# A change to a kernel

A Trainium2 kernel in raw Bass. Each change is traced through the code before it is run; then its result is given, and at the end why.

## The inputs

From the reference program:

~~~python
D_MODEL = 1024
BATCH = 1
SEQ = 512
DEPTH = 1
CHUNK = 64
N_HEADS = D_MODEL // 128
HEAD_DIM = 64
ATT_W = N_HEADS * HEAD_DIM
Q_BLOCK = 128
CONV_C = D_MODEL // 2
CONV_K = 31
PEER_HEADS = 8
PEER_DK = 128
PEER_DHALF = PEER_DK // 2
N_KEYS = 128
N_EXPERTS = N_KEYS * N_KEYS
PEER_TOPK = 16
PEER_BLOCK = 128
ALPHA = (2.0 * DEPTH) ** 0.25
BETA = (8.0 * DEPTH) ** -0.25
LN_EPS = 1e-5
SPLIT_SIZES = (ATT_W, ATT_W, ATT_W, N_HEADS, CONV_C, CONV_C, D_MODEL, D_MODEL)
IN_WIDTH = int(sum(SPLIT_SIZES))
kernel_name = "hybrid_fox_conformer_peer_block"
_drawn_inputs = setup_inputs
def setup_inputs(seed: int = 0) -> dict:
    key = jax.random.key(seed)
    ks = jax.random.split(key, 24)
    f32 = jnp.float32
    nrm = lambda k, shp: jax.random.normal(k, shp, f32)
    L, D = DEPTH, D_MODEL
    return {
        "x": nrm(ks[0], (BATCH, SEQ, D)),
        "c": nrm(ks[1], (BATCH, D)),
        "w_mod": nrm(ks[2], (L, D, 6 * D)) * (0.5 * D ** -0.5),
        "b_mod": nrm(ks[3], (L, 6 * D)) * 0.02,
        "w_in": nrm(ks[4], (L, D, IN_WIDTH)) * D ** -0.5,
        "b_f": jax.random.uniform(ks[5], (L, N_HEADS), f32, 1.0, 5.0),
        "conv_w": nrm(ks[6], (L, CONV_K, CONV_C)) * CONV_K ** -0.5,
        "conv_b": nrm(ks[7], (L, CONV_C)) * 0.02,
        "conv_ln_g": 1.0 + 0.02 * nrm(ks[8], (L, CONV_C)),
        "conv_ln_b": 0.02 * nrm(ks[9], (L, CONV_C)),
        "w_attn_out": nrm(ks[10], (L, ATT_W, D)) * (ATT_W ** -0.5 * BETA),
        "w_conv_out": nrm(ks[11], (L, CONV_C, D)) * (CONV_C ** -0.5 * BETA),
        "w_out": nrm(ks[12], (L, D, D)) * (D ** -0.5 * BETA),
        "ln1_g": 1.0 + 0.02 * nrm(ks[13], (L, D)),
        "ln1_b": 0.02 * nrm(ks[14], (L, D)),
        "peer_wq": nrm(ks[15], (L, D, PEER_HEADS * PEER_DK)) * D ** -0.5,
        "peer_sub_keys": nrm(ks[16], (L, 2, N_KEYS, PEER_DHALF)) * PEER_DHALF ** -0.5,
        "peer_u": nrm(ks[17], (L, N_EXPERTS, D)) * D ** -0.5,
        "peer_v": nrm(ks[18], (L, N_EXPERTS, D)) * BETA,
        "ln2_g": 1.0 + 0.02 * nrm(ks[19], (L, D)),
        "ln2_b": 0.02 * nrm(ks[20], (L, D)),
    }
def setup_inputs(seed=0):
    import zlib
    import numpy as np
    out = dict(_drawn_inputs(seed))
    spreads = {}
    factors = {'conv_b': 3.061, 'conv_ln_g': 3.967, 'conv_ln_b': 4.261, 'ln2_g': 2.835, 'ln2_b': 2.949}
    for name, (base, spread) in spreads.items():
        noise = np.random.default_rng([zlib.crc32(name.encode()), seed]).standard_normal(out[name].shape)
        drawn = base * np.exp(spread * noise) if base else spread * noise
        out[name] = __import__('jax').numpy.asarray(drawn.astype(out[name].dtype))
    for name, factor in factors.items():
        out[name] = (out[name] * factor).astype(out[name].dtype)
    return out
~~~

## The kernel

This version passes the check below. Parts that the changes do not touch are left out, as marked.

~~~python
from contextlib import ExitStack
import concourse.bass as bass
from concourse import mybir
F32 = mybir.dt.float32
F32R = mybir.dt.float32r
I32 = mybir.dt.int32
U32 = mybir.dt.uint32
ALU = mybir.AluOpType
ACT = mybir.ActivationFunctionType
AX = mybir.AxisListType.X
P = 128
D = 1024
T = 512
KD = D // P
TT = T // P
HEADS = 8
DH = 64
# ... lines 18 to 23 left out
NK = 128
# ... lines 25 to 29 left out
HALF = D // 2
Q0, K0, F0, V0, C0, G0 = 0, 4, 8, 9, 13, 21
Y0, O0, W0, NBLK = 37, 45, 53, 61
RAW = 4
SPL = 3
STREAM = [("mod", 0), ("mod", 8), ("mod", 1), ("mod", 9), ("w", 0), ("mod", 2), ("w", 1), ("mod", 10), ("w", 2)]
# ... lines 36 to 43 left out
NCAND = sum(na * nb for _, na, nb in RECTS)
CH = NK
GR = 8
TD = TT - 1
TN = TD * P
TB = 32
NTB = TN // TB
TOK = 4
WIDE = 8
NBT = P // TOK
NG = CH // GR
# ... lines 55 to 71 stand in the diff
        base = (nc.sbuf_base + 31) // 32 * 32
        def sb(name, shape, dt, kb):
            return nc.alloc_sbuf_tensor_at(name, shape, dt, offset=base + int(kb * KB))
        def sem(name):
            return ctx.enter_context(nc.semaphore(name))
        bank = [ctx.enter_context(nc.psum_tensor(f"bank{i}", [P, 512], F32)) for i in range(8)]
        act_hi = sb("act_hi", [P, KD, T], F32R, 0)
        act_lo = sb("act_lo", [P, KD, T], F32R, 16)
        raw = sb("raw", [P, RAW, D], F32, 32)
        whi = sb("whi", [P, SPL, D], F32R, 48)
        wlo = sb("wlo", [P, SPL, D], F32R, 60)
        whi0 = sb("whi0", [P, D], F32R, 141)
        wlo0 = sb("wlo0", [P, D], F32R, 145)
        xres = sb("xres", [P, TT, D], F32, 72)
# ... lines 86 to 95 left out
        rows1 = sb("rows1", [P, 3, D], F32, 120)
# ... lines 97 to 100 left out
        xn = sb("xn", [P, TT, D], F32, 149)
# ... lines 102 to 104 left out
        cs = sb("cs", [P, D], F32, 197)
# ... lines 106 to 108 left out
        gelz = sb("gelz", [P, PS, TN], F32, 88)
        x2s = sb("x2s", [P, D], F32, 100)
        sc2 = sb("sc2", [P, 2 * PH, NK], F32, 112)
        stage = sb("stage", [P, 2, NK, TB], F32, 120)
        eq = sb("eq", [P, 2, TOPK, NCAND], F32, 192)
# ... lines 114 to 136 stand in the diff
        def small(name, shape, dt):
            n = 4
            for s in shape[1:]:
                n *= s
# ... lines 141 to 143 left out
        ident = small("ident", [P, P], F32)
# ... lines 145 to 155 left out
        idxN = small("idxN", [P, SLOTS], I32)
        idxT = small("idxT", [P, P], I32)
        own_g = small("own_g", [P, SLOTS], F32)
        own_a = small("own_a", [P, SLOTS], F32)
        assert cur[0] <= nc.sbuf_usable_end - base, cur[0]
# ... lines 161 to 168 left out
        sel = sb("sel", [P, 2, PH, TOPK], F32, 109.5)
        gsum = sb("gsum", [P, 2, PH], F32, 110.5)
        selI = sb("selI", [P, 2, P], I32, 111)
        cand = sb("cand", [P, PH, NCAND], F32, 184)
# ... lines 173 to 179 stand in the diff
        c_in = sem("c_in")
        raw_in = [sem(f"raw_in{i}") for i in range(RAW)]
        raw_free = sem("raw_free")
# ... lines 183 to 257 left out
        gel_out = [sem(f"gel_out{i}") for i in range(2)]
        back_in = [sem(f"back_in{i}") for i in range(3)]
        ug_in = [sem(f"ug_in{i}") for i in range(RING)]
        dot_r = sem("dot_r")
        own_gel = sem("own_gel")
        own_w = sem("own_w")
        wT_mm = sem("wT_mm")
        wz_r = sem("wz_r")
        vg_in = [sem(f"vg_in{i}") for i in range(RING)]
        quad_mm = sem("quad_mm")
        u_in = [sem(f"u_in{i}") for i in range(RAW)]
# ... lines 269 to 271 left out
        u_mm = sem("u_mm")
        gel_r = sem("gel_r")
        w_mul = sem("w_mul")
        w_hi = sem("w_hi")
        w_lo = sem("w_lo")
        v_in = [sem(f"v_in{i}") for i in range(VR)]
# ... lines 278 to 282 left out
        pv_add = sem("pv_add")
# ... lines 284 to 286 left out
        class Chain:
            def __init__(self, eng, s):
                self.eng, self.s, self.n = eng, s, 0
            def link(self, ins):
                self.n += 1
                ins.then_inc(self.s, 1)
                self.eng.wait_ge(self.s, self.n)
        def need(eng, s, value):
            if value > 0:
                eng.wait_ge(s, value)
        def v_slot(n, last):
            if last and 8 <= n < 12:
                return vhi2[:, n - 8, :], vlo2[:, n - 8, :]
            return vhi[:, n % VR, :], vlo[:, n % VR, :]
        def v_before(n, last):
            if last and n >= 8:
                return n - 8 if n >= 12 else None
            return n - VR
# ... lines 305 to 311 stand in the diff
        by_act = [n for n in TILES if n not in by_dve]
        def z_wait(pe, n):
            last = [m for m in TILES if m < n and z_bank[m] == z_bank[n]]
# ... lines 315 to 323 left out
        S_AT = (0, PRE_S, 2 * PRE_S, 3 * PRE_S + PRE_L)
        def on_pool(c):
            return any(c - c0 - 2 in SEARCHING for c0 in S_AT)
        def low_before(c):
            theirs = sum(on_pool(i) for i in range(c))
# ... lines 329 to 331 left out
        def _(sp):
            sp.dma_start(cs[:], cb.broadcast_to([P, D])).then_inc(c_in, 16)
            for s in range(RAW):
                sp.dma_start(raw[:, s, :], w_modt[STREAM[s][1]]).then_inc(raw_in[s], 16)
                sp.dma_start(xres[:, s, :], x[s * P:(s + 1) * P, :]).then_inc(x_in[s], 16)
            for dst, src in ((bmod[:], b_modc), (bf[:], b_fc), (convw[:], conv_wc), (convv[:], conv_vec)):
                sp.dma_start(dst, src).then_inc(small_in, 16)
            def stream(s):
                kind, n = STREAM[s]
                if s >= RAW:
                    sp.wait_ge(raw_free, s - RAW + 1)
                sp.dma_start(raw[:, s % RAW, :], w_modt[n] if kind == "mod" else wblk[n]).then_inc(raw_in[s % RAW], 16)
            s_f = AT_STREAM[("w", C0 + 2)]
            for s in range(RAW, s_f):
                stream(s)
            sp.wait_ge(f_ready, 1)
            for h in range(HEADS):
                sp.dma_start(qa[DH:DH + 1, h, :], frow[h:h + 1, 0, :]).then_inc(aug_in, 16)
                sp.dma_start(ka[DH + 1:DH + 2, h, :], frow[h:h + 1, 1, :]).then_inc(aug_in, 16)
            for s in range(s_f, len(STREAM)):
                stream(s)
            sp.wait_ge(const_r, 2)
            for side in range(2):
                sp.dma_start(keys[side * DH:(side + 1) * DH, side * NK:(side + 1) * NK],
                             keys_t[side]).then_inc(small_in, 16)
            def load_u(c):
                vector, pool_own = low_before(c - RAW + 1)
                need(sp, u_lo, vector)
# ... lines 360 to 366 stand in the diff
            sp.wait_ge(raw_free, len(STREAM))
# ... lines 368 to 420 stand in the diff
            for k in range(GR):
                load_v(NG - 1, k, 1)
            for i, t in enumerate((TD, 0, 1)):
                sp.wait_ge(y_p, i + 1)
                r = (t + 1) % TT * P
                sp.dma_start(out[r:r + P, :], xfin[:, t, :]).then_inc(y_out, 16)
            for half in range(2):
                sp.wait_ge(y_r, half + 1)
                cut = slice(half * HALF, (half + 1) * HALF)
                sp.dma_start(out[TD * P:TT * P, cut], xfin[:, TD - 1, cut]).then_inc(y_out, 16)
            sp.wait_ge(y_out, 16 * (TT + 1))
        @block.gpsimd
        def _(pool):
            ch = Chain(pool, pch)
            ch.link(nc.gpsimd.memset(ident[:], 0.0))
            ch.link(nc.gpsimd.affine_select(out=ident[:], in_=ident[:], compare_op=ALU.not_equal, fill=1.0,
# ... lines 437 to 461 left out
            for i in range(2):
                pool.dma_start(rows1[:, 1 + i, :], rows[i:i + 1].broadcast_to([P, D])).then_inc(row_in, 16)
# ... lines 464 to 482 left out
            def low_u(c):
                pool.wait_ge(u_hi, c + 1)
                nc.gpsimd.tensor_tensor(wlo[:, c % SPL, :], raw[:, c % RAW, :], whi[:, c % SPL, :].bitcast(F32),
                                        ALU.subtract).then_inc(u_lo_pool, 1)
# ... lines 487 to 509 left out
            for n in range(P):
                tok = n % 4 * QUAD + n // 4
                if n < RING:
                    pool.wait_ge(dot_r, SLOTS - RING + n + 1)
# ... lines 514 to 519 left out
            for i, t in enumerate((TD, 0, 1)):
                pool.wait_ge(xa_r, 6 + i + 1)
                nc.gpsimd.tensor_tensor(xfin[:, t, :], acc[:, t, :], rows2[:, 2, :], ALU.add).then_inc(y_p, 1)
        @block.scalar
        def _(act):
            ch = Chain(act, ach)
            def hi(n):
                s = AT_STREAM[("w", n)]
                act.wait_ge(raw_in[s % RAW], 16 * (s // RAW + 1))
                need(act, blk_mm, n - SPL + 1 if n > SPL else 0)
                nc.scalar.activation(w_parts(n)[0][:, :], raw[:, s % RAW, :], ACT.Copy).then_inc(blk_hi, 1)
# ... lines 531 to 533 left out
            def modulated(sh, sc, first, biased):
                for kd in range(KD):
                    act.wait_ge(mod_r, biased + (kd if first == 0 else 0) + 1)
                    act.wait_ge(xT_mm, first + kd + 1)
# ... lines 538 to 540 left out
                    act.wait_ge(u_raw, first + kd + 1)
# ... lines 542 to 556 left out
            for n in range(G0):
                if n > 1:
                    hi(n + 2)
                if n < F0:
                    act.wait_ge(blk_mm, n + 1)
                    dst = qa if n < K0 else ka
                    for r in range(2):
                        ins = nc.scalar.activation(dst[0:DH, 2 * (n % 4) + r, :],
                                                   bank[z_bank[n]][r * DH:(r + 1) * DH, :], ACT.Copy,
                                                   scale=DH ** -0.5 if n < K0 else 1.0)
                    ins.then_inc(z_act, 1)
# ... lines 568 to 650 left out
            for half in range(2):
                root(3 + half, slice(2 * half, 2 * half + 2))
# ... lines 653 to 656 left out
            for n in range(W0, NBLK):
# ... lines 658 to 661 left out
                if n == W0:
                    act.wait_ge(xs_mm, 1)
                    for half in range(2):
                        nc.scalar.activation(x2s[:, half * HALF:(half + 1) * HALF], bank[2 + half][:, :],
                                             ACT.Copy).then_inc(xs_r, 1)
            def part_u(c):
                act.wait_ge(u_in[c % RAW], 16 * (c // RAW + 1))
                need(act, u_mm, c - SPL + 1)
                nc.scalar.activation(whi[:, c % SPL, :], raw[:, c % RAW, :], ACT.Copy).then_inc(u_hi, 1)
# ... lines 671 to 677 stand in the diff
                if c:
                    gelu(c - 1)
                if c + 2 < CH:
                    part_u(c + 2)
            def gates(t, b):
                n = NBT * (t - 1) + b
                blk, t0 = n // (TB // TOK), b % (TB // TOK) * TOK
# ... lines 685 to 691 left out
                if t0 == TB - TOK:
                    act.wait_ge(gt_sb, n + 1)
                    act.dma_start(gates_dram[blk], stage[:, s]).then_inc(stage_out[s], 16)
# ... lines 695 to 707 stand in the diff
            selecting(0, 0)
            c0 = PRE_S
            for t in range(1, TT):
                selecting(t, c0)
                c0 += PRE_S
                if t > 1:
                    laying(t - 1, c0)
                    c0 += PRE_L
            laying(TT - 1, c0)
            def part_w(c, k):
                act.wait_ge(w_mul, c + 1)
                nc.scalar.activation(eh[:, k, :], wf[:, k % 2, :], ACT.Copy).then_inc(w_hi, 1)
            def part_v(g, n, last=False):
                act.wait_ge(v_in[n % VR], 16 * (4 * g + n // VR + 1))
                before = v_before(n, last)
                if before is not None:
                    need(act, v_mm, 16 * g + before + 1)
# ... lines 725 to 731 stand in the diff
                if j >= 4:
# ... lines 733 to 747 stand in the diff
                    elif not last:
                        part_v(g + 1, k - 5)
                    if k and not last:
                        part_w(GR * g + GR + k - 1, k - 1)
            for k in range(4, GR - 1):
                part_w(k, k)
            for g in range(NG):
                group(g, g == NG - 1)
            for i, t in enumerate((TD, 0, 1, 2)):
                root(5 + i, slice(t, t + 1))
                if i < 3:
                    act.wait_ge(scale_r, 5 + i)
                    nc.scalar.activation(acc[:, t, :], acc[:, t, :], ACT.Copy,
                                         scale=sq[:, 2, t:t + 1]).then_inc(xa_r, 1)
        @block.vector
        def _(dve):
# ... lines 764 to 766 left out
            def until(n):
                while done[0] <= AT_STREAM[("w", n)]:
                    entry()
            def entry():
                s = done[0]
                kind, n = STREAM[s]
                dve.wait_ge(raw_in[s % RAW], 16 * (s // RAW + 1))
                if kind == "mod":
# ... lines 775 to 985 left out
            def gate_bank(t, half):
                cut = slice(half * HALF, (half + 1) * HALF)
# ... lines 988 to 992 left out
            def plus_x(t, half):
                cut = slice(half * HALF, (half + 1) * HALF)
# ... lines 995 to 1041 left out
            def low_u(c):
                if on_pool(c):
                    return
                dve.wait_ge(u_hi, c + 1)
                nc.vector.tensor_tensor(wlo[:, c % SPL, :], raw[:, c % RAW, :],
                                        whi[:, c % SPL, :].bitcast(F32), ALU.subtract).then_inc(u_lo, 1)
            def dot(j):
                dve.wait_ge(ug_in[j % RING], 16 * (j // RING + 1))
                nc.vector.scalar_tensor_tensor(out=ring[:, j % RING, :], in0=ring[:, j % RING, :], scalar=1.0,
                                               in1=x2s[:], op0=ALU.mult, op1=ALU.mult,
                                               accum_out=own_a[:, j:j + 1]).then_inc(dot_r, 1)
            dots = iter(range(SLOTS))
# ... lines 1054 to 1077 left out
            def select(t, c0):
                split = [0]
                def ahead():
                    if split[0] < PRE_S:
                        low_u(c0 + split[0] + 2)
                        for _ in range(DOT_S[split[0]] if t else 0):
                            dot(next(dots))
                        split[0] += 1
                ahead()
                dve.wait_ge(sc_mm, t + 1)
                best([bank[4 + h // 2][:, (h % 2) * 256 + s * NK:(h % 2) * 256 + (s + 1) * NK] for h, s in both],
                     [sv[:, h, s, :] for h, s in both], [si[:, h, s, :] for h, s in both],
                     [sc2[:, 2 * h + s, :] for h, s in both], ahead, sc_read)
                link(nc.vector.tensor_copy(sif[:], si[:]))
                link(nc.vector.tensor_scalar(sif[:, :, 0, :], sif[:, :, 0, :], float(NK), None, ALU.mult))
                for src, dst in ((sv, cand), (sif, ecand)):
                    off = 0
                    for a, na, nb in RECTS:
                        shape = [P, PH, na, nb]
                        last = nc.vector.tensor_tensor(
                            dst[:, :, off:off + na * nb].rearrange("p h (a b) -> p h a b", b=nb),
                            src[:, :, 0, a:a + na].unsqueeze(3).broadcast_to(shape),
# ... lines 1100 to 1110 stand in the diff
                nc.vector.tensor_tensor(cv[:], cv[:], gsum[:, 1, :].unsqueeze(2).broadcast_to([P, PH, TOPK]),
                                        ALU.subtract).then_inc(gate_sub, 1)
                def compare(h):
                    shape = [P, TOPK, NCAND]
                    nc.vector.tensor_tensor(eq[:, h % 2], posf[:, h, :].unsqueeze(2).broadcast_to(shape),
                                            iota[:, 0:NCAND].unsqueeze(1).broadcast_to(shape),
                                            ALU.is_equal).then_inc(eq_r, 1)
                def numbered(h):
                    dve.wait_ge(eq_r, 8 * t + (h + 1))
                    nc.vector.tensor_tensor(eq[:, h % 2], eq[:, h % 2],
                                            ecand[:, h, :].unsqueeze(1).broadcast_to([P, TOPK, NCAND]),
# ... lines 1122 to 1125 left out
                for h in heads:
                    ahead()
# ... lines 1128 to 1156 left out
            def one_hots(t, o):
                shape = [P, WIDE, NK]
                n = P // WIDE * (t - 1) + o
                need(dve, gt_mm, 2 * n - 2)
                row = one[o % 2]
                part = slice(o * WIDE, (o + 1) * WIDE)
                keys_of = iota[:].unsqueeze(1).broadcast_to(shape)
                link(nc.vector.tensor_tensor(row[:, 1], selT[:, 0, part].unsqueeze(2).broadcast_to(shape), keys_of,
                                             ALU.is_equal))
                nc.vector.tensor_tensor(row[:, 0], selT[:, 1, part].unsqueeze(2).broadcast_to(shape), keys_of,
                                        ALU.is_equal)
                nc.vector.tensor_tensor(row[:, 1], row[:, 1], selT[:, 2, part].unsqueeze(2).broadcast_to(shape),
                                        ALU.mult).then_inc(one_r, 1)
            def laying(t, c0):
                one_hots(t, 0)
# ... lines 1172 to 1179 stand in the diff
            transposed(0)
            dve.wait_ge(xs_r, 2)
            c0 = PRE_S
            for t in range(1, TT):
                select(t, c0)
                c0 += PRE_S
                if t > 1:
                    laying(t - 1, c0)
                    c0 += PRE_L
# ... lines 1189 to 1203 stand in the diff
                                        ALU.subtract).then_inc(w_lo, 1)
            def low_v(g, n, last=False):
                dve.wait_ge(v_hi, 16 * g + n + 1)
                hi_slot, lo_slot = v_slot(n, last)
                nc.vector.tensor_tensor(lo_slot, vraw[:, n % VR, :], hi_slot.bitcast(F32),
                                        ALU.subtract).then_inc(v_lo, 1)
            def wait_sum(g, half, t):
                if t < TD - 1 or (g == NG - 1 and half == 1):
                    dve.wait_ge(pv_mm, 2 * (TD - 1) * g + (TD - 1) * half + t + 1)
                else:
                    dve.wait_ge(v_mm, 16 * g + GR * half + GR)
            def add(g, half, first):
                for t in range(TD):
# ... lines 1217 to 1223 stand in the diff
                        nc.vector.tensor_tensor(dst, dst, src, ALU.add).then_inc(pv_add, 1)
            def residual(t, half):
                cut = slice(half * HALF, (half + 1) * HALF)
                dve.wait_ge(pv_add, 2 * TD * (NG - 1))
                link(nc.vector.tensor_tensor(acc[:, t, cut], acc[:, t, cut], rows2[:, 0, cut], ALU.mult))
                return nc.vector.scalar_tensor_tensor(out=xfin[:, t, cut], in0=xfin[:, t, cut], scalar=ALPHA,
                                                      in1=acc[:, t, cut], op0=ALU.mult, op1=ALU.add)
# ... lines 1231 to 1237 stand in the diff
                dve.wait_ge(pv_add, 2 * TD * (NG - 1) + TD * half + t + 1)
                link(nc.vector.tensor_tensor(xfin[:, t, cut], xfin[:, t, cut], acc[:, t, cut], ALU.add))
                return bn(xfin, t, half)
            def own_rows(half):
                cut = slice(half * HALF, (half + 1) * HALF)
                link(nc.vector.tensor_tensor(acc[:, TD, cut], bank[6 + half][:, :], rows2[:, 0, cut], ALU.mult))
                link(nc.vector.scalar_tensor_tensor(out=xfin[:, TD, cut], in0=xfin[:, TD, cut], scalar=ALPHA,
                                                    in1=acc[:, TD, cut], op0=ALU.mult, op1=ALU.add))
                return bn(xfin, TD, half)
            def group(g, first=False, last=False):
                for k in range(GR):
                    if k == 0:
                        if first is not True:
                            add(g - 1, 1, first == "second")
                            low_w(g, GR - 2)
                        weigh(g, GR - 1)
                        low_w(g, GR - 1)
                    if last and k == 0:
                        dve.wait_ge(w_mul, CH)
                        diagonals(dg2, 40)
                    if last and k == 3:
                        gate_row(rows2[:, 0, :], 0, 2)
                        dve.wait_ge(x1_in, 32)
                        dve.wait_ge(g_row, 2)
                    if last and k > 2:
                        if k < 3 + TD:
                            link(residual(k - 3, 0))
# ... lines 1265 to 1275 stand in the diff
                else:
                    add(g, 0, first is True)
                for k in range(GR):
                    if k + 11 < 16:
                        low_v(g, k + 11, last)
                    elif not last:
                        low_v(g + 1, k - 5)
                    if k and not last:
# ... lines 1284 to 1301 stand in the diff
                        if t > 1:
                            link(residual(t, 1))
                    dve.wait_ge(quad_mm, QUAD)
# ... lines 1305 to 1313 stand in the diff
                if j >= 4:
                    weigh(0, j - 4)
                    low_w(0, j - 4)
                if j >= 5:
                    low_v(0, j - 5)
            for k in range(4, GR - 1):
                weigh(0, k)
                low_w(0, k)
            for g in range(NG):
                group(g, (True, "second", False)[min(g, 2)], g == NG - 1)
            dve.wait_ge(fin_in, 32)
            for t in range(TD):
                last_gated(t, 1)
                scales(last_sum(t, 1), 6 + t, shift=t < TD - 1, ts=slice(t, t + 1),
                       meanwhile=lambda: centred(acc, xfin, rows2, t))
            for half in range(2):
                finished(xfin, acc, rows2, TD - 1, slice(half * HALF, (half + 1) * HALF)).then_inc(y_r, 1)
        @block.tensor
        def _(pe):
            mm = nc.tensor.matmul
            def three(o, wh, wl, mh, ml, start, stop):
                mm(o, wh, mh, start=start, stop=False)
                mm(o, wh, ml, start=False, stop=False)
                return mm(o, wl, mh, start=False, stop=stop)
# ... lines 1338 to 1441 left out
            def branch_block(n, j, src_hi, src_lo, first):
                low_ready(n)
                for r in range(2):
                    for k in range(AT):
                        pe.wait_ge(part_lo, first + k + 1)
# ... lines 1447 to 1500 left out
            def first_product(c, kds=range(KD)):
                if kds[0] == 0:
                    if on_pool(c):
                        pe.wait_ge(u_lo_pool, low_before(c + 1)[1])
                    else:
                        pe.wait_ge(u_lo, low_before(c + 1)[0])
                    need(pe, gel_r, c - 1)
                for kd in kds:
                    w = slice(kd * P, (kd + 1) * P)
                    last = three(bank[c % 2][:, 0:TN], whi[:, c % SPL, w], wlo[:, c % SPL, w],
                                 act_hi[:, kd, P:T], act_lo[:, kd, P:T], kd == 0, kd == KD - 1)
                if kds[-1] == KD - 1:
                    last.then_inc(u_mm, 1)
# ... lines 1514 to 1519 left out
            def sel_T(t):
                pe.wait_ge(sel_r, t + 1)
                pe.wait_ge(xs_r, 2)
                need(pe, selT_sb, t)
                need(pe, gt_sb, NBT * (t - 1))
                for r in range(2):
                    if t or r == 0:
                        last = nc.tensor.transpose(bank[2][:, r * P:(r + 1) * P],
                                                   sel[:, r, :, :].rearrange("p h k -> p (h k)"), ident[:])
                last.then_inc(selT_mm, 1)
            def token_gates(t, b):
                n = NBT * (t - 1) + b
                pe.wait_ge(one_r, n // 2 + 1)
                need(pe, gt_sb, n - 1)
# ... lines 1534 to 1541 left out
            def selecting(t, c0):
                for j in range(PRE_S):
                    first_product(c0 + j)
                    if j == PRE_S // 2 and t + 1 < TT:
                        retrieval_scores(t + 1)
# ... lines 1547 to 1553 stand in the diff
            c0 = PRE_S
            for t in range(1, TT):
                selecting(t, c0)
                c0 += PRE_S
                if t > 1:
                    laying(t - 1, c0)
# ... lines 1560 to 1579 stand in the diff
                last.then_inc(v_mm, 1)
# ... lines 1581 to 1586 stand in the diff
                for half in range(2):
                    for j in range(4):
                        last = mm(bank[6 + half][j * QUAD:(j + 1) * QUAD, :], wz[:, j * QUAD + i, :],
                                  ring[:, (4 * i + j) % RING, half * HALF:(half + 1) * HALF],
# ... lines 1591 to 1613 stand in the diff
            g = NG - 1
            pe.wait_ge(g_row, 2)
            for t in range(TD):
                c = slice(t * P, (t + 1) * P)
                pe.wait_ge(pv_add, 2 * TD * (g - 1) + TD + t + 1)
                for k in range(GR):
# ... lines 1620 to 1626 stand in the diff
    import concourse.bacc as _bacc
    from concourse import mybir as _mybir
    from concourse.bass_utils import run_bass_kernel_spmd as _run
    a = {k: np.asarray(v) for k, v in inputs.items()}
    def tiles(w):
        return w.reshape(KD, P, -1, P).transpose(2, 1, 0, 3).reshape(-1, P, D)
    def branch(w):
        return w.reshape(AT, P, 4, 2, P).transpose(2, 1, 3, 0, 4).reshape(4, P, D)
# ... lines 1635 to 1638 left out
    wv = w_in[:, o[2]:o[3]].reshape(4, 2, P, AW).transpose(0, 2, 1, 3).reshape(4, P, D)
    pairs = np.stack([tiles(w_in[:, ca:cbc]), tiles(w_in[:, cbc:gates])], 1).reshape(2 * CT, P, D)
    branches = np.concatenate([branch(a["w_attn_out"][0]), branch(a["w_conv_out"][0])])
    w_out = a["w_out"][0].reshape(4, 2, P, 2, HALF).transpose(3, 0, 2, 1, 4).reshape(8, P, D)
# ... lines 1643 to 1645 left out
    arrays = {
# ... lines 1647 to 1649 left out
        "w_modt": a["w_mod"][0].T.reshape(MODT, P, D),
# ... lines 1651 to 1670 left out
~~~

## The check

Each version is built for the chip and then run in the instruction-level simulator with its race detector on. The run must end, and the outputs must be finite and agree with the reference within bounds. A version can fail by a data race, a semaphore race, a deadlock, NaN or inf, wrong values, a read of memory that it has not written, or a refusal by the build. The simulator fills memory that was never written with NaN and refuses most reads of bytes that still belong to an earlier tile. The race detector takes semaphore waits and drains, with what follows from them, as order. Queue order serves between TensorE's matmuls and transposes, except in the row-tile case below; on another engine it does not order a compute instruction's write after an earlier compute instruction's read, whatever the distance. It also counts as data races, when nothing orders them, two engines on one PSUM bank and 32-partition quadrant, reads included; two matmuls from different row tiles of one tiling mode into one bank and quadrant; and two Pool instructions in which different Q7 cores both read or both write the same 16 partitions, the cores being counted from each operand's start partition. A wait on an engine's compute instruction covers its earlier compute instructions. Most reads of SBUF or PSUM bytes last written under another tensor's name are refused, padding included.

## Change 1, to the kernel above

~~~diff
--- before.py
+++ after.py
@@ -55,17 +55,20 @@
 SLOTS = PH * TOPK
 RING = 8
 QUAD = 32
-PRE_S, PRE_L, FILL = 18, 16, 8
-assert TT * PRE_S + TD * PRE_L + FILL == CH
+PRE_S, PRE_L, FILL = 14, 8, 8
+SPILL = TT * PRE_S + TD * PRE_L
+BESIDE = (CH - SPILL) // GR
+PRE = SPILL + FILL
 PS = 8
 VR = 4
-DOT_S = (0,) * 6 + (1, 1, 0, 0) + (2, 2, 2, 2, 2, 2, 1, 1)
-DOT_G = 8
-DOT_GROUPS = 3
-SEARCHING = (0, 1, 2, 3, 4, 5, 8, 9)
-W_GROUP = DOT_GROUPS
+DOT_S = (0,) * 8 + (1, 0, 1, 0, 1, 1)
+DOT_F = (2, 2, 2, 2, 1, 1, 1, 1)
+DOT_G = 2
+SEARCHING = (0, 1, 2, 3, 4, 5, 7)
+W_GROUP = BESIDE - 2
 V_GROUP = W_GROUP + 1
-assert len(DOT_S) == PRE_S and TD * (sum(DOT_S) + PRE_L) + FILL + DOT_G * DOT_GROUPS == SLOTS
+assert len(DOT_S) == PRE_S and len(DOT_F) == FILL
+assert TD * (sum(DOT_S) + PRE_L) + sum(DOT_F) + DOT_G * GR * V_GROUP == SLOTS
 def build(nc, x, cb, b_modc, w_modt, wblk, b_fc, conv_wc, conv_vec, keys_t, u_t, u_tab, v_tab, rows, out):
     with ExitStack() as ctx:
         KB = 1024
@@ -114,23 +117,23 @@
         selT = sb("selT", [P, 3, P], F32, 199)
         one = [sb(f"one{i}", [P, 2, WIDE, NK], F32, kb) for i, kb in enumerate((184, 112))]
         ring = sb("ring", [P, RING, D], F32, 152)
-        acc = sb("acc", [P, TT, D], F32, 0)
-        wz = sb("wz", [P, P, QUAD], F32, 12)
-        wT = sb("wT", [P, P], F32, 28)
+        acc = sb("acc", [P, TT, D], F32, 184)
+        gring = sb("gring", [P, 2, NTB, 4, TB], F32, 72)
+        wf = sb("wf", [P, 2, TN], F32, 84)
+        vhi = sb("vhi", [P, VR, HALF], F32R, 104)
+        vlo = sb("vlo", [P, VR, HALF], F32R, 112)
+        eh = sb("eh", [P, GR, TN], F32R, 120)
+        el = sb("el", [P, GR, TN], F32R, 132)
+        vraw = sb("vraw", [P, VR, HALF], F32, 144)
+        eye = sb("eye", [P, QUAD, QUAD], F32, 0)
+        gback = sb("gback", [P, 3, 2, TN], F32, 4)
+        wT = sb("wT", [P, P], F32, 13)
+        wz = sb("wz", [P, P, QUAD], F32, 16)
         xfin = sb("xfin", [P, TT, D], F32, 32)
         rows2 = sb("rows2", [P, 3, D], F32, 48)
         dg2 = sb("dg2", [P, KD, P], F32, 60)
         vhi2 = sb("vhi2", [P, VR, HALF], F32R, 64)
-        gring = sb("gring", [P, 2, NTB, 4, TB], F32, 72)
-        wf = sb("wf", [P, 2, TN], F32, 84)
         vlo2 = sb("vlo2", [P, VR, HALF], F32R, 88)
-        eye = sb("eye", [P, QUAD, QUAD], F32, 96)
-        vlo = sb("vlo", [P, VR, HALF], F32R, 112)
-        eh = sb("eh", [P, GR, TN], F32R, 120)
-        el = sb("el", [P, GR, TN], F32R, 132)
-        vraw = sb("vraw", [P, VR, HALF], F32, 144)
-        vhi = sb("vhi", [P, VR, HALF], F32R, 184)
-        gback = sb("gback", [P, 3, 2, TN], F32, 192)
         outg = sb("outg", [P, TT, D], F32, 149)
         dg1 = sb("dg1", [P, KD, P], F32, 189)
         cur = [201 * KB]
@@ -173,7 +176,7 @@
         cand2 = sb("cand2", [P, PH, NCAND], F32, 186)
         ecand = sb("ecand", [P, PH, NCAND], F32, 188)
         gates_dram = nc.dram_tensor("gates_by_key", [NTB, P, NK, TB], F32, kind="Internal").ap()
-        gel_dram = nc.dram_tensor("gelu_ahead", [CH // 4, P, 4, TN], F32, kind="Internal").ap()
+        gel_dram = nc.dram_tensor("gelu_ahead", [SPILL // 4, P, 4, TN], F32, kind="Internal").ap()
         x1_dram = nc.dram_tensor("x_after_first", [TT, P, D], F32, kind="Internal").ap()
         small_in = sem("small_in")
         x_in = [sem(f"x_in{t}") for t in range(TT)]
@@ -305,7 +308,12 @@
         def w_parts(n):
             return (whi0, wlo0) if n == 0 else (whi[:, n % SPL, :], wlo[:, n % SPL, :])
         Y_BANK = (0, 2, 6, 4)
-        PV_BANK = ((2, 3, 4), (0, 1, 5))
+        def pv_bank(g, half, t):
+            if half == 0:
+                return bank[2 + t]
+            return bank[(5, 6, 7)[t] if g < V_GROUP else (0, 1, 5)[t]]
+        def chunk(n):
+            return (n + SPILL) % CH
         TILES = list(range(V0)) + list(range(C0, Y0))
         z_bank = {n: (n % 3 if n < V0 else (n - C0) % 4 if n < G0 else (n - G0) % 3) for n in TILES}
         by_dve = [n for n in TILES if n == F0 or (C0 <= n < G0 and (n - C0) % 2 == 0)]
@@ -360,7 +368,7 @@
                 need(sp, u_lo_pool, pool_own)
                 sp.dma_start(raw[:, c % RAW, :], u_t[c]).then_inc(u_in[c % RAW], 16)
             def load_v(g, k, half):
-                n, c = half * GR + k, GR * g + k
+                n, c = half * GR + k, chunk(GR * g + k)
                 need(sp, v_lo, 16 * g + n - VR + 1)
                 src = v_half[c, half]
                 sp.dma_start(vraw[:, n % VR, :], src).then_inc(v_in[n % VR], 16)
@@ -368,53 +376,58 @@
             def store_gel(m):
                 sp.wait_ge(gel_r, 4 * m + 4)
                 sp.dma_start(gel_dram[m], gelz[:, m % 2 * 4:m % 2 * 4 + 4, :]).then_inc(gel_out[m % 2], 16)
-            for c in range(CH):
+            for c in range(PRE):
                 load_u(c)
-                if c % 4 == 3 and c > 3:
+                if c % 4 == 3 and 0 < c // 4 <= SPILL // 4:
                     store_gel(c // 4 - 1)
             def load_g(q):
                 need(sp, w_mul, 4 * q - 4)
-                sp.dma_start(gring[:, q % 2], gates_dram[:, :, 4 * q:4 * q + 4, :].rearrange("b p i t -> p b i t")
+                c = chunk(4 * q)
+                sp.dma_start(gring[:, q % 2], gates_dram[:, :, c:c + 4, :].rearrange("b p i t -> p b i t")
                              ).then_inc(g_in[q % 2], 16)
             def load_back(pr):
-                m = pr // 2
-                need(sp, w_mul, 2 * pr - 4)
+                m = chunk(2 * pr) // 4
+                sp.wait_ge(u_mm, CH)
+                sp.wait_ge(w_mul, 2 * pr - 4)
                 sp.wait_ge(gel_out[m % 2], 16 * (m // 2 + 1))
                 sp.dma_start(gback[:, pr % 3], gel_dram[m, :, 2 * (pr % 2):2 * (pr % 2) + 2, :]
                              ).then_inc(back_in[pr % 3], 16)
             for i in range(2):
                 sp.wait_ge(stage_out[i], 16 * (NTB // 2))
-            for i in range(3):
-                load_back(i)
             for i in range(2):
                 load_g(i)
             for k in range(VR):
                 load_v(0, k, 0)
-            store_gel(CH // 4 - 1)
-            def group(g):
+            for c in range(PRE, PRE + RAW):
+                load_u(c)
+            def first_half(g):
                 for k in range(GR):
                     if g > 0 or k >= VR:
                         load_v(g, k, 0)
-                    pr = (GR * g + k) // 2 - 1
-                    if k % 2 == 0 and 3 <= pr + 3 < CH // 2 and pr >= 0:
-                        load_back(pr + 3)
-                    if k % 4 == 0 and pr > 0 and pr // 2 + 2 < CH // 4:
-                        load_g(pr // 2 + 2)
+                    pr = (GR * g + k) // 2 + 2
+                    if k % 2 == 0 and BESIDE * GR // 2 <= pr < CH // 2:
+                        load_back(pr)
+                    q = (GR * g + k) // 4 + 1
+                    if k % 4 == 0 and 2 <= q < CH // 4:
+                        load_g(q)
+            def second_half(g):
+                c = PRE + RAW + GR * g
+                for j in range(3):
+                    if c + j < CH:
+                        load_u(c + j)
                 for k in range(GR):
                     load_v(g, k, 1)
+                    if k + 3 < GR and c + k + 3 < CH:
+                        load_u(c + k + 3)
             for g in range(NG - 2):
-                group(g)
+                first_half(g)
+                second_half(g)
             sp.wait_ge(x1_out, 16)
             sp.dma_start(xfin[:, 0:TD, :], x1_dram[1:TT].rearrange("t p d -> p t d")).then_inc(x1_in, 16)
             sp.dma_start(xfin[:, TD, :], x1_dram[0]).then_inc(x1_in, 16)
-            group(NG - 2)
-            for k in range(GR):
-                load_v(NG - 1, k, 0)
-                pr = (CH - GR + k) // 2 - 1
-                if k % 2 == 0 and pr + 3 < CH // 2:
-                    load_back(pr + 3)
-                if k == 0:
-                    load_g(CH // 4 - 1)
+            first_half(NG - 2)
+            second_half(NG - 2)
+            first_half(NG - 1)
             sp.wait_ge(w_mul, CH)
             for i in range(2):
                 sp.dma_start(rows2[:, 1 + i, :], rows[2 + i:3 + i].broadcast_to([P, D])).then_inc(fin_in, 16)
@@ -671,7 +684,9 @@
             def gelu(c):
                 m = c // 4
                 act.wait_ge(u_mm, c + 1)
-                if c % 4 == 0 and m > 1:
+                if c >= PRE:
+                    act.wait_ge(w_mul, c - PRE + 1)
+                elif c % 4 == 0 and m > 1:
                     act.wait_ge(gel_out[m % 2], 16 * (m // 2))
                 nc.scalar.activation(gelz[:, c % PS, :], bank[c % 2][:, 0:TN], ACT.Gelu_apprx_tanh).then_inc(gel_r, 1)
             def ahead(c):
@@ -695,13 +710,13 @@
             def selecting(t, c0):
                 for j in range(PRE_S):
                     ahead(c0 + j)
-                    if j == 12:
+                    if j == 9:
                         act.wait_ge(gate_sub, t + 1)
                         nc.scalar.activation(sel[:, 1, :, :], cv[:], ACT.Exp).then_inc(gate_exp, 1)
             def laying(t, c0):
                 for b in range(NBT):
-                    if b % 2 == 0:
-                        ahead(c0 + b // 2)
+                    if b % 4 == 0:
+                        ahead(c0 + b // 4)
                     gates(t, b)
             part_u(0)
             part_u(1)
@@ -725,7 +740,7 @@
                 hi_slot, _ = v_slot(n, last)
                 nc.scalar.activation(hi_slot, vraw[:, n % VR, :], ACT.Copy).then_inc(v_hi, 1)
             for j in range(FILL):
-                ahead(CH - FILL + j)
+                ahead(SPILL + j)
                 if j == 4:
                     for i in range(2):
                         act.wait_ge(stage_out[i], 16 * (NTB // 2))
@@ -733,15 +748,22 @@
                     part_w(j - 4, j - 4)
                 if j >= 5:
                     part_v(0, j - 5)
-            gelu(CH - 1)
+            gelu(PRE - 1)
             def group(g, last=False):
                 for k in range(GR):
                     if k == 0:
                         part_w(GR * g + GR - 1, GR - 1)
+                    c = PRE + GR * g + k
+                    if k and c < CH:
+                        gelu(c - 1)
+                    if c + 2 < CH:
+                        part_u(c + 2)
                     part_v(g, k + 3, last)
-                    if g == W_GROUP and k == 0:
-                        act.wait_ge(dot_r, SLOTS)
-                        nc.scalar.activation(own_a[:], own_a[:], ACT.Gelu_apprx_tanh).then_inc(own_gel, 1)
+                if PRE + GR * g < CH:
+                    gelu(PRE + GR * g + GR - 1)
+                if g == W_GROUP:
+                    act.wait_ge(dot_r, SLOTS)
+                    nc.scalar.activation(own_a[:], own_a[:], ACT.Gelu_apprx_tanh).then_inc(own_gel, 1)
                 for k in range(GR):
                     if k + 11 < 16:
                         part_v(g, k + 11, last)
@@ -1100,11 +1122,11 @@
                             src[:, :, 1, 0:nb].unsqueeze(2).broadcast_to(shape), ALU.add)
                         off += na * nb
                 link(last)
-                while split[0] < 8:
+                while split[0] < 7:
                     ahead()
                 best([cand[:, h, :] for h in heads], [cv[:, h, :] for h in heads],
                      [pos[:, h, :] for h in heads], [cand2[:, h, :] for h in heads], lambda: None)
-                while split[0] < 10:
+                while split[0] < 8:
                     ahead()
                 nc.vector.tensor_copy(posf[:], pos[:])
                 link(nc.vector.tensor_copy(gsum[:, 1, :], cv[:, :, 0]))
@@ -1172,8 +1194,9 @@
                 for o in range(P // WIDE):
                     if o + 1 < P // WIDE:
                         one_hots(t, o + 1)
-                    low_u(c0 + o + 2)
-                    dot(next(dots))
+                    if o % 2 == 1:
+                        low_u(c0 + o // 2 + 2)
+                        dot(next(dots))
             low_u(0)
             low_u(1)
             select(0, 0)
@@ -1189,15 +1212,20 @@
                 transposed(t)
             laying(TT - 1, c0)
             def weigh(g, k):
-                c = GR * g + k
-                q, pr = c // 4, c // 2
-                dve.wait_ge(back_in[pr % 3], 16 * (pr // 3 + 1))
+                n = GR * g + k
+                c, q, pr = chunk(n), n // 4, n // 2
+                if g < BESIDE:
+                    dve.wait_ge(gel_r, c + 1)
+                    src = gelz[:, c % PS, :]
+                else:
+                    dve.wait_ge(back_in[pr % 3], 16 * ((pr - BESIDE * GR // 2) // 3 + 1))
+                    src = gback[:, pr % 3, c % 2, :]
                 dve.wait_ge(g_in[q % 2], 16 * (q // 2 + 1))
                 need(dve, v_mm, 16 * g + k - 7)
-                need(dve, w_lo, c - 1)
+                need(dve, w_lo, n - 1)
                 nc.vector.tensor_tensor(wf[:, k % 2, :].rearrange("p (b t) -> p b t", t=TB),
-                                        gback[:, pr % 3, c % 2, :].rearrange("p (b t) -> p b t", t=TB),
-                                        gring[:, q % 2, :, c % 4, :], ALU.mult).then_inc(w_mul, 1)
+                                        src.rearrange("p (b t) -> p b t", t=TB),
+                                        gring[:, q % 2, :, n % 4, :], ALU.mult).then_inc(w_mul, 1)
             def low_w(g, k):
                 dve.wait_ge(w_hi, GR * g + k + 1)
                 nc.vector.tensor_tensor(el[:, k, :], wf[:, k % 2, :], eh[:, k, :].bitcast(F32),
@@ -1217,7 +1245,7 @@
                     wait_sum(g, half, t)
                     need(dve, pv_add, 2 * TD * g + TD * half + t - 2 * TD + 1)
                     dst = acc[:, t, half * HALF:(half + 1) * HALF]
-                    src = bank[PV_BANK[half][t]][:, :]
+                    src = pv_bank(g, half, t)[:, :]
                     if first:
                         nc.vector.tensor_copy(dst, src).then_inc(pv_add, 1)
                     else:
@@ -1231,7 +1259,7 @@
             def last_gated(t, half):
                 cut = slice(half * HALF, (half + 1) * HALF)
                 wait_sum(NG - 1, half, t)
-                nc.vector.tensor_tensor(acc[:, t, cut], bank[PV_BANK[half][t]][:, :], rows2[:, 0, cut],
+                nc.vector.tensor_tensor(acc[:, t, cut], pv_bank(NG - 1, half, t)[:, :], rows2[:, 0, cut],
                                         ALU.mult).then_inc(pv_add, 1)
             def last_sum(t, half):
                 cut = slice(half * HALF, (half + 1) * HALF)
@@ -1265,11 +1293,11 @@
                         if k in (3, 7):
                             link(residual(k // 4, 1))
                     low_v(g, k + 3, last)
-                    if g < DOT_GROUPS:
-                        dot(next(dots))
-                    if g == W_GROUP and k == 3:
-                        dve.wait_ge(own_gel, 1)
-                        nc.vector.tensor_tensor(own_a[:], own_a[:], own_g[:], ALU.mult).then_inc(own_w, 1)
+                    if PRE + GR * g + k + 2 < CH:
+                        low_u(PRE + GR * g + k + 2)
+                    if g < V_GROUP:
+                        for _ in range(DOT_G):
+                            dot(next(dots))
                 if last:
                     for t in range(TD):
                         last_gated(t, 0)
@@ -1284,18 +1312,23 @@
                         weigh(g + 1, k - 1)
                         if k < GR - 1:
                             low_w(g + 1, k - 1)
-                    if g == W_GROUP and k == 0:
-                        for i in range(2):
-                            dve.wait_ge(gel_out[i], 16 * (CH // 8))
+                    if g == W_GROUP and k == 1:
+                        dve.wait_ge(own_gel, 1)
+                        nc.vector.tensor_tensor(own_a[:], own_a[:], own_g[:], ALU.mult).then_inc(own_w, 1)
+                    if g == W_GROUP and k == 4:
+                        dve.wait_ge(u_mm, CH)
                         nc.vector.tensor_tensor(eye[:], iota[:, 0:QUAD].unsqueeze(2).broadcast_to([P, QUAD, QUAD]),
                                                 iota[:, 0:QUAD].unsqueeze(1).broadcast_to([P, QUAD, QUAD]),
                                                 ALU.is_equal)
+                    if g == W_GROUP and k == 5:
                         dve.wait_ge(wT_mm, 1)
-                        link(nc.vector.tensor_copy(wT[:], bank[6][:, 0:P]))
-                    if g == W_GROUP and k in (1, 3, 5, 7):
-                        part = slice(k // 2 * QUAD, (k // 2 + 1) * QUAD)
-                        nc.vector.tensor_tensor(wz[:, part, :], wT[:, part].unsqueeze(2).broadcast_to([P, QUAD, QUAD]),
-                                                eye[:], ALU.mult).then_inc(wz_r, 1)
+                        link(nc.vector.tensor_copy(wT[:], bank[0][:, 0:P]))
+                    if g == W_GROUP and k > 5:
+                        for i in (2 * k - 12, 2 * k - 11):
+                            part = slice(i * QUAD, (i + 1) * QUAD)
+                            nc.vector.tensor_tensor(wz[:, part, :],
+                                                    wT[:, part].unsqueeze(2).broadcast_to([P, QUAD, QUAD]),
+                                                    eye[:], ALU.mult).then_inc(wz_r, 1)
                 if last:
                     for t in range(TD):
                         last_sum(t, 0)
@@ -1305,9 +1338,9 @@
                     own_rows(0)
                     scales(own_rows(1), 5, ts=slice(TD, TT), meanwhile=lambda: centred(acc, xfin, rows2, TD))
             for j in range(FILL):
-                if CH - FILL + j + 2 < CH:
-                    low_u(CH - FILL + j + 2)
-                dot(next(dots))
+                low_u(SPILL + j + 2)
+                for _ in range(DOT_F[j]):
+                    dot(next(dots))
                 if j == 4:
                     for i in range(2):
                         dve.wait_ge(stage_out[i], 16 * (NTB // 2))
@@ -1547,7 +1580,7 @@
             def laying(t, c0):
                 for b in range(NBT):
                     token_gates(t, b)
-                    first_product(c0 + b // 2, range(b % 2 * 4, b % 2 * 4 + 4))
+                    first_product(c0 + b // 4, range(b % 4 * 2, b % 4 * 2 + 2))
             retrieval_scores(0)
             selecting(0, 0)
             sel_T(0)
@@ -1560,20 +1593,18 @@
                     c0 += PRE_L
                 sel_T(t)
             laying(TT - 1, c0)
-            for c in range(CH - FILL, CH):
+            for c in range(SPILL, PRE):
                 first_product(c)
             pe.wait_ge(gt_sb, NBT * TD)
             def second_product(g, k, half):
                 n = half * GR + k
                 pe.wait_ge(v_lo, 16 * g + n + 1)
                 pe.wait_ge(w_lo, GR * g + k + 1)
-                if g == 0 and k == 0 and half == 1:
-                    pe.wait_ge(gel_r, CH)
                 for t in range(TD):
                     if k == 0:
                         need(pe, pv_add, 2 * TD * (g - 1) + TD * half + t + 1)
                     c = slice(t * P, (t + 1) * P)
-                    last = three(bank[PV_BANK[half][t]][:, :], eh[:, k, c], el[:, k, c], vhi[:, n % VR, :], vlo[:, n % VR, :],
+                    last = three(pv_bank(g, half, t)[:, :], eh[:, k, c], el[:, k, c], vhi[:, n % VR, :], vlo[:, n % VR, :],
                                  k == 0, k == GR - 1)
                     if k == GR - 1 and t < TD - 1:
                         last.then_inc(pv_mm, 1)
@@ -1581,6 +1612,7 @@
             def quad(i):
                 if i == 0:
                     pe.wait_ge(wz_r, 4)
+                    pe.wait_ge(pv_add, 2 * TD * V_GROUP)
                 for j in range(4):
                     n = 4 * i + j
                     pe.wait_ge(vg_in[n % RING], 16 * (n // RING + 1))
@@ -1591,23 +1623,29 @@
                                   start=i == 0, stop=i == QUAD - 1)
                 last.then_inc(quad_mm, 1)
             def beside(g, half, k):
-                if k in ((3, 7), (4,))[half]:
-                    i = 3 * (g - V_GROUP) + 2 * half + k // 4 % 2 * (1 - half)
-                    if 0 <= i < QUAD:
+                r = g - V_GROUP
+                four = 0 <= r < 2
+                first = 4 * r if r < 2 else 8 + 3 * (r - 2)
+                if 0 <= r and (k in (3, 7) if half == 0 or four else k == 4):
+                    i = first + 2 * half + (k == 7)
+                    if i < QUAD:
                         quad(i)
             def group(g, last=False):
                 for k in range(GR):
+                    if PRE + GR * g + k < CH:
+                        first_product(PRE + GR * g + k)
                     second_product(g, k, 0)
                     if last and k == 2:
                         pe.wait_ge(pv_add, 2 * TD * g)
                         gate_row(dg2, 0, 2)
-                    if g == W_GROUP and k == 6:
-                        pe.wait_ge(own_w, 1)
-                        nc.tensor.transpose(bank[6][:, 0:P], own_a[:], ident[:]).then_inc(wT_mm, 1)
                     beside(g, 0, k)
                 if not last:
                     for k in range(GR):
                         second_product(g, k, 1)
+                        if g == W_GROUP and k == 3:
+                            pe.wait_ge(own_w, 1)
+                            pe.wait_ge(gel_r, CH)
+                            nc.tensor.transpose(bank[0][:, 0:P], own_a[:], ident[:]).then_inc(wT_mm, 1)
                         beside(g, 1, k)
             for g in range(NG):
                 group(g, g == NG - 1)
@@ -1620,7 +1658,7 @@
                     if t == 0:
                         pe.wait_ge(v_lo, 16 * g + GR + k + 1)
                     h, l = v_slot(GR + k, True)
-                    ins = three(bank[PV_BANK[1][t]][:, :], eh[:, k, c], el[:, k, c], h, l, k == 0, k == GR - 1)
+                    ins = three(pv_bank(g, 1, t)[:, :], eh[:, k, c], el[:, k, c], h, l, k == 0, k == GR - 1)
                 ins.then_inc(pv_mm, 1)
 def kernel(**inputs):
     import numpy as np
~~~

### Trace

1. Hunks in order.
- Constants: PRE_S 14, PRE_L 8, FILL 8, SPILL 80, BESIDE 6, PRE 88, W_GROUP 4, V_GROUP 5, new dot tables.
- Layout: acc to 184K, vhi to 104K, eye, gback, wT and wz to 0–32K, the rest listed again at the old places.
- gel_dram shrinks to 20 blocks. `pv_bank` and `chunk` are new.
- SP: u loads are split, store_gel covers m 0–19, load_back waits u_mm, groups are split in halves.
- ACT: gelu guard, j==9, laying every 4 tokens-blocks, groups carry part_u and gelu.
- DVE: select thresholds, laying, weigh source, low_u and dots in groups, later own_w/eye/wT/wz.
- PE: laying in kd pairs, first products in groups, wT into bank 0, new quad schedule.

2. Do the counts close? SPILL is 4·14+3·8=80. Dots: 3·(4+8)+12+2·8·5=128=SLOTS. S_AT gives 0, 14, 28, 50, and select(3) starts at 14+14+14+8=50. These agree.

3. Laying. PE runs b=0..31 with kds `b % 4 * 2` and one more, so each of 8 chunks gets kd 0–7. ACT calls ahead at b=0,4,..,28. DVE calls low_u(c0+o//2+2) at odd o. For m=3, DVE at o=7 needs part_u(c0+5) from ACT at b=12. That needs tokens through b=11, hence one_hots 5, already issued. No cycle.

4. Selecting. Can ACT block at j==9? Gate_sub needs DVE splits through 7, thus part_u(c0+9), made by ahead(c0+7). ACT is already past it. PE's retrieval_scores sits after product c0+7, and the first search appears to use six splits. The inside of `best` and the Pool gather loop are left out, so their pacing against the new tables is not readable.

5. Layout in KB.
- Front: act_hi/act_lo 0–32, raw 32–48, whi/wlo 48–72. eye 0–4, gback 4–13, wT 13–13.5, wz 16–32 lie over act.
- Middle: gring 72–84, wf 84–87, gelz 88–100, x2s 100–104, vhi 104–112, vlo 112–120, eh to 132, el to 144, vraw to 152, ring to 184, acc to 200, small from 201.
- No two live together except by the waits traced below.

6. vhi over sel, gsum and selI (109.5–112). The first write is part_v(0,0) at FILL j=5 on ACT. PE reads sel in sel_T(3) before laying's token products. ACT has followed those through stage work, and at j==4 waits stage_out. PE reached token_gates only through one_r, which covers DVE's earlier sel work. Declarations filling 104–109.5 are left out.

7. acc over one[0], eq and selT. The first write is add(0,0) on DVE after pv_mm, a PE completion later than all token_gates, so reads of one[0] are over. acc[:, TD] at 196–200 meets selT only in own_rows, long after one_hots.

8. gelz reuse. For c=80, m=20: gel_out[0]≥160, exactly the ten even stores 0..18; c=84 waits the ten odd ones. For c=88, w_mul≥1 means weigh n=0, chunk 80, slot 0, has read it. For c=127, w_mul≥40 means n=39, chunk 119, slot 7. Exact. SP stores m=19 at c=83, waiting gel_r 80 from ahead(80), whose inputs are loaded.

9. weigh. g=0,k=0: chunk 80, gel_r≥81. g=5,k=7: chunk 127, gel_r≥128. g=6,k=0: n=48, chunk 0, pr=24, slot 0, back_in≥16. load_back(24): m=0, w_mul≥44. pr=63: m=19, columns 2–3, inside 20 blocks. The slot's former reader is n=2pr−5, so `w_mul, 2 * pr - 4` is exact. `n % 4` matches since 80 is a multiple of 4.

10. Does SP load back in time? pr=24 is issued at g=5,k=4. pr=26 is issued in first_half(6),k=0 after v_lo≥93, which is low_v(5,12) at DVE second-half k=1. DVE wants pr=26 at weigh(6,4), k=5. pr=27 needs v_lo≥95 (k=3) and w_mul≥50 (k=2), and is wanted at k=7. No cycle.

11. u loads beside groups. load_u(88..91) need lows 84..87, made at FILL j=2..5; part_u(88) comes at j=6, so order holds. In group 0 DVE calls low_u(90+k). Chunk 92 is wanted at k=2; SP issues it after load_v(0,7,0), which needs v_lo≥4 from k=0. load_u(94) needs low 90, also k=0. load_u(97) needs low 93 and v_lo≥7, both k=3, for use at k=7. Group 4 ends with load_u(127) after 124..126; wanted at k=5.

12. ACT, DVE and PE inside a group. part_u(c+2) waits u_mm≥c, product c−1, which PE issues at k−1. PE's product c waits gelu(c−2), which ACT issues at k−1. gelu(PRE+8g+k−1) waits weigh(g,k−1), done in the earlier half; weigh(g,7) is at DVE k=0 and needs gelu(87+8g), issued at ACT's previous half end. No loop.

13. PSUM. First products use 0 and 1 through group 4; sums use 2–4 and 5–7. At group 5 half 1 moves to 0,1,5. Who still reads bank 5? add(4,1,t=0); PE writes bank 5 for t=2 after pv_add≥30. Bank 0 held wT; DVE's linked copy precedes add(4,1), and PE waits pv_add≥28. GELU reads ended by `pe.wait_ge(gel_r, CH)`. Quads on 6 and 7 wait `pv_add, 2 * TD * V_GROUP`=30, so the sums there are drained. The PSUM page's bank × quadrant rule is respected.

14. Own tile at group 4. dot_r 128 arrives at DVE first-half k=7; ACT then GELUs; DVE multiplies at k=1; PE transposes after k=3. DVE waits wT_mm at k=5, where weigh(5,4) needs v_mm 77, PE's k=4; PE's transpose needs only own_w, so it is free. eye at k=4 waits u_mm 128, covering act reads for wT and wz too. The link on wT's copy completes eye before k=6, meeting the Trainium skill's same-engine warning in "VectorE: DVE Perf Modes". Parts at k=6: 0,1; k=7: 2,3; wz_r reaches 4.

15. Quads: groups 5 and 6 run 0–7; groups 7–14 run three each, 8–31; group 15 none. All 32 occur once, in order.

16. Late overlays: gback waits u_mm 128; xfin over raw follows on SP behind that wait, and PE's products imply ACT and DVE had finished raw. vlo2 over gelz and vhi2 over wlo are written in group 15, far past group 5.

17. Weighing: no printed line opens a race or a cycle. The riskiest access is gback over act_hi, closed by `sp.wait_ge(u_mm, CH)`; next is bank 0/5 reuse, closed by the per-t pv_add waits. What remains is Pool's hidden loop and the unseen tensors at 104–109.5. The forecast is a pass.

Verdict before the run: it passes the check (chance of passing: 82 in 100).

### Result

The version passed the check.

## Why change 1 passed

A near version deadlocked:

~~~text
DeadlockException: Deadlock detected!
simulate(): machine quiescent with 6 timeline(s) still parked — deadlock:
  Core 0: DVE waits for SP, SP waits for DVE.
  Core 0: DVE is stuck at I-7843 (EventSemaphore, just before kernel.py:1225): g_in0 (Sem233) is 16 and must be >= 32. SP I-752 (DMACopy, kernel.py:386) would add 16, but SP is stuck at it; 13 more instructions would add to it.
  Core 0: SP is stuck at I-752 (DMACopy, kernel.py:386): w_mul (Sem223) is 8 and must be >= 12. DVE I-7844 (TensorTensor, kernel.py:1225) would add 1, but comes 1 instruction after I-7843, where DVE is stuck; 119 more instructions would add to it.
[cut]
~~~

From that version to this one:

~~~diff
--- before.py
+++ after.py
@@ -408,6 +408,7 @@
                     if k % 2 == 0 and BESIDE * GR // 2 <= pr < CH // 2:
                         load_back(pr)
-                    if k % 4 == 0 and 2 < pr // 2 + 1 < CH // 4 and pr > 3:
-                        load_g(pr // 2 + 1)
+                    q = (GR * g + k) // 4 + 1
+                    if k % 4 == 0 and 2 <= q < CH // 4:
+                        load_g(q)
             def second_half(g):
                 c = PRE + RAW + GR * g
~~~

The gate ring is where this schedule could most easily have stopped. `weigh` waits for `g_in[q % 2]` at `16 * (q // 2 + 1)`, so every q from 0 to 31 must be loaded once and in order. SP preloads 0 and 1. In `first_half`, `q = (GR * g + k) // 4 + 1` with `2 <= q < CH // 4` gives q=2 at chunk index 4, q=3 at 8, and q=31 at 120.

The order also closes. `load_g(2)` needs w_mul 4, which the FILL loop supplies. `load_g(3)` needs w_mul 8 and follows a v load needing v_lo 13, which DVE reaches at k=1 of group 0's second half. Weighing n=12 comes only at k=5.

The near version used `pr // 2 + 1` with pr already advanced by 2. At index 0 its guard rejects the load; at 4 it loads q=3, at 8 it loads q=4. Block 2 is never loaded. DVE, with w_mul at 8, therefore waits for g_in0 at 32 while it holds 16. SP waits for w_mul 12, exactly `4 * q - 4` for q=4. Both numbers are in the message, and each side waits for the other.

The rule comes from the code: a counting wait needs its own load to be issued before the queue blocks on later progress.

On a chip. No chip run of this version is shown, and a pass in the simulator leaves that open.

The trace in hindsight. The forecast was right, but no step traced `load_g`, the place where the near version hung. Step 10 followed only `load_back`, and step 9 checked only `n % 4`. The counts in steps 8 to 15 are right, and those steps close the reuse of gelz, gback and the banks.

Step 14 is false in "PE's transpose needs only own_w": PE also waits `pe.wait_ge(gel_r, CH)` there. That adds no cycle, because ACT issues `gelu(127)` before the GELU of own_a on which own_w depends.

Step 4 is false in "splits through 7, thus part_u(c0+9)": 7 is in `SEARCHING`, so Pool makes that low part. The last one DVE makes is at split 6, which needs part_u(c0+8).

Step 6 is false in "The first write is part_v(0,0) at FILL j=5": slot 0 is 104–106 KB. The first slot meeting sel is slot 2, part_v(0,2) at j=7.

Step 4's search pacing and step 6's 104–109.5 KB range rested on left-out lines; the pass settles both for the simulator.

To carry over. When a ring's prefetch index is rewritten during a loop restructure, list the block loaded at each of the first trips beside the preloaded ones, and check that none is skipped and that each load's own wait is met before its reader needs it.
